# A change to a kernel

A Trainium2 kernel in raw Bass for eight cores. Each change is traced through the code before it is run; then its result is given, and at the end why.

## The inputs

From the reference program:

~~~python
D_MODEL = 1024
BATCH = 16
SEQ = 2048
DEPTH = 2
A_HEADS = 8
A_NOPE = 64
A_ROPE = 32
A_V = 64
A_Q_LORA = 256
A_KV_LORA = 128
ROPE_THETA = 10000.0
Q_BLOCK = 128
B_HEADS = 8
B_HEAD_DIM = 64
B_GROUPS = ((128, 1), (512, 4), (2048, 16))
C_HEADS = 8
C_KV_HEADS = 2
C_HEAD_DIM = 64
C_RADIUS = 128
N_BUCKETS = 32
MAX_DISTANCE = 1024
D_FF_DENSE = 2816
N_EXPERTS = 8
TOP_K = 2
D_FF_EXPERT = 3584
N_BRANCH = 3
EPS = 1e-6
NEG_INF = -1e30
A_COLS = A_Q_LORA + A_KV_LORA + A_ROPE
B_COLS = 3 * B_HEADS * B_HEAD_DIM
C_COLS = (C_HEADS + 2 * C_KV_HEADS) * C_HEAD_DIM
G_COLS = N_BRANCH * D_MODEL
IN_COLS = A_COLS + B_COLS + C_COLS + G_COLS
kernel_name = 'hybrid_gated_mla_dilated_swa_moe_encoder'
def setup_inputs(seed: int = 0) -> dict:
    key = jax.random.key(seed)
    ks = iter(jax.random.split(key, 32))
    n_dense = (DEPTH + 1) // 2
    n_moe = DEPTH // 2
    L = DEPTH
    def nrm(shape, scale):
        return jax.random.normal(next(ks), shape, jnp.float32) * scale
    def gain(shape):
        return 1.0 + nrm(shape, 0.05)
    return {
        'x': nrm((BATCH, SEQ, D_MODEL), 1.0),
        'norm1_g': gain((L, D_MODEL)),
        'w_in': nrm((L, D_MODEL, IN_COLS), D_MODEL ** -0.5),
        'q_norm_g': gain((L, A_Q_LORA)),
        'w_uq': nrm((L, A_Q_LORA, A_HEADS * (A_NOPE + A_ROPE)), A_Q_LORA ** -0.5),
        'kv_norm_g': gain((L, A_KV_LORA)),
        'w_ukv': nrm((L, A_KV_LORA, A_HEADS * (A_NOPE + A_V)), A_KV_LORA ** -0.5),
        'sink_logit': nrm((L, C_HEADS), 0.5),
        'rel_bias': nrm((N_BUCKETS, B_HEADS + C_HEADS), 0.5),
        'w_branch_a': nrm((L, A_HEADS * A_V, D_MODEL), (A_HEADS * A_V) ** -0.5),
        'w_branch_b': nrm((L, B_HEADS * B_HEAD_DIM, D_MODEL), (B_HEADS * B_HEAD_DIM) ** -0.5),
        'w_branch_c': nrm((L, C_HEADS * C_HEAD_DIM, D_MODEL), (C_HEADS * C_HEAD_DIM) ** -0.5),
        'w_out': nrm((L, D_MODEL, D_MODEL), D_MODEL ** -0.5),
        'norm2_g': gain((L, D_MODEL)),
        'ffn_w_gate': nrm((n_dense, D_MODEL, D_FF_DENSE), D_MODEL ** -0.5),
        'ffn_w_up': nrm((n_dense, D_MODEL, D_FF_DENSE), D_MODEL ** -0.5),
        'ffn_w_down': nrm((n_dense, D_FF_DENSE, D_MODEL), D_FF_DENSE ** -0.5),
        'router_w': nrm((n_moe, D_MODEL, N_EXPERTS), D_MODEL ** -0.5),
        'exp_w_gate': nrm((n_moe, N_EXPERTS, D_MODEL, D_FF_EXPERT), D_MODEL ** -0.5),
        'exp_w_up': nrm((n_moe, N_EXPERTS, D_MODEL, D_FF_EXPERT), D_MODEL ** -0.5),
        'exp_w_down': nrm((n_moe, N_EXPERTS, D_FF_EXPERT, D_MODEL), D_FF_EXPERT ** -0.5),
        'final_g': gain((D_MODEL,)),
    }
~~~

## The kernel

This version passes the check below. Parts that the changes do not touch are left out, as marked.

~~~python
import math
from contextlib import ExitStack
import numpy as np
import concourse.bass as bass
import concourse.mybir as mybir
from concourse.bass_utils import run_bass_kernel_spmd
F32 = mybir.dt.float32
BF16 = mybir.dt.bfloat16
I32 = mybir.dt.int32
AF = mybir.ActivationFunctionType
ALU = mybir.AluOpType
AX = mybir.AxisListType
S = 2048
D = 1024
KC = 8
NT = 4
TW = 512
NL = 2
A_COLS = 416
B0 = 416
C0 = 1952
G0 = 2720
IN_COLS = 5792
# ... lines 24 to 33 stand in the diff
ENGS = ["pe", "act", "dve", "pool", "sp"]
SEM_ROLL = 24000
ARENA_GROUPS = ("Y", "A")
NG = DFE // 512
NTOK = NSEQ * S
BLK = 512
NBLK = NTOK * 2 // BLK + NE - 1
NPAD = NBLK - NTOK * 2 // BLK
# ... lines 42 to 50 stand in the diff
        self.sem = prog._new_sem("s_" + name)
        self.count = 0
class Prog:
    def __init__(self, nc, stack):
# ... lines 55 to 67 left out
    def _new_sem(self, name):
        s = self.stack.enter_context(self.nc.semaphore(name))
        self.sems.append(s)
        return len(self.sems) - 1
    def _deps(self, eng, reads, writes):
        deps = []
        for k in reads:
            st = self.state.get(k)
# ... lines 76 to 90 left out
        waits = []
        for tok, kind in deps:
# ... lines 93 to 96 left out
            key = (eng, semid)
# ... lines 98 to 100 left out
            waits.append((semid, val))
# ... lines 102 to 133 left out
    def op(self, eng, fn, reads=(), writes=()):
        waits = self._deps(eng, reads, writes)
        if self.eng_cnt[eng] >= SEM_ROLL:
            self.nroll += 1
            self.eng_sem[eng] = self._new_sem("e_%s_%d" % (eng, self.nroll))
            self.eng_cnt[eng] = 0
        self.eng_cnt[eng] += 1
        tok = (self.eng_sem[eng], self.eng_cnt[eng], eng, False)
        self.ops[eng].append((fn, waits, self.eng_sem[eng], 1))
        self._update(tok, reads, writes)
    def dma(self, eng, fn, slot, reads=(), writes=()):
        waits = self._deps(eng, reads, writes)
        slot.count += 16
        tok = (slot.sem, slot.count, eng, True)
        self.ops[eng].append((fn, waits, slot.sem, 16))
        self._update(tok, reads, writes)
    def wait_all(self, eng, keys):
        waits = self._deps(eng, keys, ())
        self.ops[eng].append((None, waits, None, 0))
# ... lines 153 to 179 left out
def _t5_bucket(rel):
    nb = 16
    max_exact = 8
    ret = np.where(rel > 0, nb, 0)
    n = np.abs(rel)
    nf = np.maximum(n, 1).astype(np.float32)
    large = max_exact + (np.log(nf / np.float32(max_exact)) / np.float32(math.log(1024 / max_exact))
                         * np.float32(nb - max_exact)).astype(np.int32)
    large = np.minimum(large, nb - 1)
    return ret + np.where(n < max_exact, n, large)
def _const_tables():
    half = 16
    inv = (np.float32(10000.0) ** (-np.arange(half, dtype=np.float32) / np.float32(half))).astype(np.float32)
    ang = np.arange(S, dtype=np.float32)[:, None] * inv[None, :]
    cos = np.cos(ang).astype(np.float32).T
    sin = np.sin(ang).astype(np.float32).T
    rope = np.ones((128, S), np.float32)
    rope[64:80] = cos
# ... lines 198 to 214 stand in the diff
    nc = bass.Bass("TRN2", target_bir_lowering=False)
    def din(name, shape, dt=F32):
        return nc.dram_tensor(name, list(shape), dt, kind="ExternalInput").ap()
    x_d = din("x", [nseq, S, D])
    w_in_d = din("w_in", [NL, D, IN_COLS])
# ... lines 220 to 245 left out
    ebf_d = [nc.dram_tensor("ebf%d" % i, [NE * NG * 128, 4096], BF16, kind="Internal").ap() for i in range(3)]
    tab_d = nc.dram_tensor("tab", [TROWS // 4, 8], I32, kind="Internal").ap()
    tab_rows = bass.AP(tab_d.tensor, 0, [[2, TROWS], [1, 2]])
    xres_d = nc.dram_tensor("xres", [XROWS, D], F32, kind="Internal").ap()
# ... lines 250 to 255 stand in the diff
    with ExitStack() as st:
        P = Prog(nc, st)
        def sb(name, shape, dt):
            return st.enter_context(nc.sbuf_tensor(name, list(shape), dt))
        xT = sb("xT", [128, KC, S], F32)
        hT = sb("hT", [128, KC, S], BF16)
        arena = sb("arena", [128, 49152], BF16)
        wx = sb("wx", [128, 7168], BF16)
        ident = sb("ident", [128, 128], F32)
        onesb = sb("onesb", [128, 128], BF16)
        cst = sb("cst", [128, 8], F32)
        csum = sb("csum", [128, 8], F32)
        gains = sb("gains_sb", [128, 40], F32)
# ... lines 269 to 275 stand in the diff
            return arena[:, off:off + 2 * n].bitcast(F32)
        slots = {}
        def slot(name):
            if name not in slots:
                slots[name] = Slot(P, name)
            return slots[name]
        PSK = [("PS", i) for i in range(8)]
        def mm(out, lhsT, rhs, start, stop, reads, writes):
            P.op("pe", lambda e: e.matmul(out, lhsT=lhsT, rhs=rhs, start=start, stop=stop), reads, writes)
        def tr(out, in_, reads, writes):
            P.op("pe", lambda e: e.transpose(out, in_, ident[:]), reads, writes)
        def act(out, in_, func, reads, writes, scale=None, bias=None, accum=None):
            kw = {}
            if accum is not None:
                kw["accum_out"] = accum
            if scale is not None:
                kw["scale"] = scale
            if bias is not None:
                kw["bias"] = bias
            P.op("act", lambda e: e.activation(out=out, in_=in_, func=func, **kw), reads, writes)
        def cp(eng, out, in_, reads, writes):
            if eng == "act":
                P.op("act", lambda e: e.activation(out=out, in_=in_, func=AF.Copy), reads, writes)
            else:
                P.op(eng, lambda e: e.tensor_copy(out=out, in_=in_), reads, writes)
        def tt(out, in0, in1, op, reads, writes, eng="dve"):
            P.op(eng, lambda e: e.tensor_tensor(out=out, in0=in0, in1=in1, op=op), reads, writes)
        def ts(out, in0, s1, op0, reads, writes, s2=None, op1=None, eng="dve"):
            if op1 is None:
                P.op(eng, lambda e: e.tensor_scalar(out=out, in0=in0, scalar1=s1, scalar2=None, op0=op0), reads, writes)
            else:
                P.op(eng, lambda e: e.tensor_scalar(out=out, in0=in0, scalar1=s1, scalar2=s2, op0=op0, op1=op1),
                     reads, writes)
# ... lines 309 to 311 left out
        def recip(out, in_, reads, writes):
            P.op("dve", lambda e: e.reciprocal(out=out, in_=in_), reads, writes)
        def memset(eng, ap, val, writes):
            P.op(eng, lambda e: e.memset(ap, val), (), writes)
        def dma(eng, out, in_, sl, reads, writes):
            P.dma(eng, lambda e: e.dma_start(out=out, in_=in_), sl, reads, writes)
# ... lines 318 to 326 left out
        def precast(n):
            for _ in range(n):
                if precast_todo:
                    w, r = precast_todo.pop(0)
                    src = exp_src[w][r * 128:(r + 1) * 128, :].rearrange("p (a c) -> (p a) c", c=2048)
                    dst = ebf_d[w][r * 128:(r + 1) * 128, :].rearrange("p (a c) -> (p a) c", c=2048)
                    dma("pool", dst, src, slot("pre"), [], [("D", "ebf", w, r)])
# ... lines 334 to 338 left out
        memset("dve", cst[:, 0:1], EPS, [("C", "cst")])
        dma("sp", ident[:], c_ident_d, slot("ident"), [], [("C", "ident")])
        dma("sp", gains[:], gains_d, slot("gains"), [], [("C", "gains")])
        dma("sp", qg[:], qg_d, slot("qg"), [], [("C", "qg")])
# ... lines 343 to 353 stand in the diff
        for j in range(GW // 512):
            mm(ps[6][0:16, :], rb_sb[0:32, :], oh_sb[0:32, j * 512:(j + 1) * 512], True, True,
               [("A", "oh"), ("A", "rb")], [PSK[6]])
            act(gexp_sb[0:16, j * 512:(j + 1) * 512], ps[6][0:16, :], AF.Exp, [PSK[6]], [("A", "gexp", j)])
# ... lines 358 to 363 stand in the diff
        Qb = [cv(U + i * 2048, 2048) for i in range(2)]
        Kb = [cv(U + 4096 + i * 2048, 2048) for i in range(2)]
        Vb = [cv(U + 8192 + i * 2048, 2048).rearrange("p (b c) -> p b c", b=16) for i in range(2)]
        Pt = [cv(U + 12288 + i * 512, 512) for i in range(3)] + [cv(U + 14848, 512)]
        SB = [0, 1, 2, 7]
        rd = cv(U + 13824, 512, F32)
        dtmp = cv(U + 14848, 512, F32)
        R = U + 15872
# ... lines 372 to 376 left out
        def rmsnorm_tile(t, gcol, out_fn, out_keys_fn, nbank):
# ... lines 378 to 385 left out
            for kc in range(KC):
                stt(out_fn(kc), xT[:, kc, tsl], gains[:, gcol + kc:gcol + kc + 1], rstd, ALU.mult, ALU.mult,
                    [("X", kc, t), ("A", "rstd"), ("C", "gains")], out_keys_fn(kc))
        def norm_to_h(gcol):
# ... lines 390 to 396 stand in the diff
            chunk = ychunk0 + h // 2
            DEPTH = 3
            fillers = list(fillers)
# ... lines 400 to 406 stand in the diff
            queue = []
            fdone = [0]
# ... lines 409 to 420 stand in the diff
                pb_, pkb, pqt, first, last = queue.pop(0)
                ob = 3 + (pqt % 2)
                mm(ps[ob][:, :], V[:, pkb, :], Pt[pb_], first, last, [("A", "Pt", pb_), vkey], [PSK[ob]])
                if last:
                    finalize(pqt)
            for si, (qt, kb, first, last) in enumerate(steps):
# ... lines 427 to 439 stand in the diff
                while fdone[0] < nfill and fdone[0] * total_steps < (si + 1) * nfill:
                    fillers[fdone[0]]()
                    fdone[0] += 1
            while queue:
# ... lines 444 to 447 left out
        def mixer_a(l):
# ... lines 449 to 455 left out
            Wq = cv(R, 2048).rearrange("p (k h c) -> p k h c", k=2, h=8)
            Wkv = cv(R + 2048, 1024)
            Wa = cv(R + 3072, 3072).rearrange("p (k c) -> p k c", k=8)
            Wkpe = cv(R + 6144, 1024).rearrange("p (k c) -> p k c", k=8)
            win = w_in_d[l].rearrange("(k p) c -> p k c", p=128)
            memset("pool", Vb[0][:, :, 64:128], 1.0, [("A", "V", 0)])
            memset("pool", Vb[1][:, :, 0:64], 1.0, [("A", "V", 1)])
            dma("sp", rope, c_rope_d, slot("rope"), [], [("Y", "rope")])
            dma("pool", Wa, win[:, :, 0:384], slot("Wa"), [], [("A", "Wa")])
# ... lines 465 to 470 stand in the diff
                dma("pool", Wq[:, kc, :, 96:112], wuq[:, kc, :, 80:96], slot("Wq"), [], [("A", "Wq")])
                dma("pool", Wq[:, kc, :, 112:128], wuq[:, kc, :, 64:80], slot("Wq"), [], [("A", "Wq")])
            dma("pool", Wkv, w_ukv_d[l], slot("Wkv"), [], [("A", "Wkv")])
            for t in range(NT):
                tsl = slice(t * TW, (t + 1) * TW)
                hk = [("H", kc, t) for kc in range(KC)]
                for c in range(3):
                    for kc in range(KC):
                        mm(ps[c][:, :], Wa[:, kc, c * 128:(c + 1) * 128], hT[:, kc, tsl], kc == 0, kc == KC - 1,
                           [("A", "Wa"), hk[kc]], [PSK[c]])
                for kc in range(KC):
# ... lines 482 to 487 stand in the diff
                act(sdA[:, 0, :], ps[4][:, :], AF.Sqrt, [PSK[4], ("C", "cst")], [("Y", "sdA", 0)], scale=1.0 / 256, bias=cst[:, 0:1])
                act(sdA[:, 1, :], ps[5][:, :], AF.Sqrt, [PSK[5], ("C", "cst")], [("Y", "sdA", 1)], scale=1.0 / 128, bias=cst[:, 0:1])
                recip(sdA[:, 0, :], sdA[:, 0, :], [("Y", "sdA", 0)], [("Y", "sdA", 0)])
                recip(sdA[:, 1, :], sdA[:, 1, :], [("Y", "sdA", 1)], [("Y", "sdA", 1)])
# ... lines 492 to 502 left out
            def proj_chunks(h):
                hb = h % 2
                voff = 64 if hb else 0
                chunks = []
                def mk_t(t):
                    def f():
                        tsl = slice(t * TW, (t + 1) * TW)
                        for kc in range(2):
                            mm(ps[5][:, :], Wq[:, kc, h, :], qnT[:, kc, tsl], kc == 0, kc == 1,
                               [("A", "Wq"), ("Y", "qnT", kc, t)], [PSK[5]])
                        tt(Qb[hb][:, tsl], ps[5][:, :], rope[:, tsl], ALU.mult, [PSK[5], ("Y", "rope")], [("A", "Q", hb, t)])
                        mm(ps[5][0:64, :], Wkv[:, h * 128:h * 128 + 64], kvnT[:, tsl], True, True,
                           [("A", "Wkv"), ("Y", "kvnT", t)], [PSK[5]])
                        cp(EVAC, Kb[hb][0:64, tsl], ps[5][0:64, :], [PSK[5]], [("A", "K", hb, t)])
                    return f
                def mk_v(half):
                    def f():
                        bank = 6
                        pv = ps[bank][:, :].rearrange("p (b c) -> p b c", b=8)
                        for j in range(8):
                            tb = half * 8 + j
                            mm(pv[:, j, :], kvnT[:, tb * 128:(tb + 1) * 128], Wkv[:, h * 128 + 64:h * 128 + 128], True, True,
                               [("A", "Wkv"), ("Y", "kvnT", tb // 4)], [PSK[bank]])
                        cp(EVAC, Vb[hb][:, half * 8:half * 8 + 8, voff:voff + 64], pv, [PSK[bank]], [("A", "V", hb)])
                    return f
                for t in range(NT):
                    chunks.append(mk_t(t))
                for half in range(2):
                    chunks.append(mk_v(half))
                return chunks
            for c in proj_chunks(0):
# ... lines 534 to 658 stand in the diff
            Wg = [wx[:, i * 2048:(i + 1) * 2048].rearrange("p (k c) -> p k c", k=8) for i in range(2)]
            Wbr = [wx[:, 4096 + i * 1024:4096 + (i + 1) * 1024].rearrange("p (k c) -> p k c", k=4) for i in range(2)]
            gsb = [wx[:, 6144 + i * 512:6144 + (i + 1) * 512] for i in range(2)]
            win = w_in_d[l].rearrange("(k p) c -> p k c", p=128)
            n = 0
            m = 0
            for cp in range(4):
                for b in range(3):
                    wi = n % 2
                    n += 1
                    col = G0 + b * 1024 + cp * 256
# ... lines 670 to 1007 left out
        def finish():
# ... lines 1009 to 1016 left out
            nb = NTOK // 128
# ... lines 1018 to 1026 left out
        for s in range(nseq):
            fence()
            xs = [cv(i * 2048, 1024, F32) for i in range(2)]
            for tb in range(16):
                bi = tb % 2
                dma("sp", xs[bi], x_d[s, tb * 128:(tb + 1) * 128, :], slot("xs%d" % bi), [], [("A", "xs", bi)])
                for half in range(2):
                    bank = (2 * tb + half) % 2
                    pv = ps[bank][:, :].rearrange("p (k c) -> p k c", k=4)
                    for k4 in range(4):
                        kc = half * 4 + k4
                        tr(pv[:, k4, :], xs[bi][:, kc * 128:(kc + 1) * 128], [("A", "xs", bi), ("C", "ident")], [PSK[bank]])
                    cp("act" if half == 0 else "dve", xT[:, half * 4:half * 4 + 4, tb * 128:(tb + 1) * 128], pv, [PSK[bank]],
                       [("X", half * 4 + k4, tb // 4) for k4 in range(4)])
            for l in range(NL):
                base = l * 10
# ... lines 1043 to 1054 stand in the diff
                if dbg == ("y", s, l):
                    dma("sp", dbg_d, arena[:, 0:24576], slot("dbg"), [("Y", "dump")], [("D", "dbg")])
                    fence()
                if stop >= base + 5:
# ... lines 1059 to 1071 left out
        P.wait_all("sp", final_keys)
        P.emit()
    return nc
class KeyList(tuple):
    pass
# ... lines 1077 to 1085 left out
    rope, oh, mult, ident = _const_tables()
# ... lines 1087 to 1107 left out
    tab = np.zeros((TROWS, 2), np.int32)
# ... lines 1109 to 1135 left out
~~~

## The check

Each version is built for the chip and then run in the instruction-level simulator with its race detector on. The run must end, and the outputs must be finite and agree with the reference within bounds. A version can fail by a data race, a semaphore race, a deadlock, NaN or inf, wrong values, a read of memory that it has not written, or a refusal by the build. The simulator fills memory that was never written with NaN and refuses most reads of bytes that still belong to an earlier tile.

## Change 1, to the kernel above

~~~diff
--- before.py
+++ after.py
@@ -24,10 +24,7 @@
 DFF = 2816
 NE = 8
 DFE = 3584
-GW = 3072
-D0 = 1536
-HW = 2945
-HWP = 2946
+GW = 2048
 EPS = 1e-6
 NCORES = 8
 NSEQ = 2
@@ -42,9 +39,6 @@
 TROWS = NE * NTOK + NPAD * BLK
 XROWS = NTOK + BLK
 RC_W8, RC_I, RC_B, RC_EO, RC_GP, RC_P = 0, 8, 16, 40, 48, 56
-TAB_ENG = "dve"
-QK_REP = 1
-KR_BC = 128
 EVAC = "dve"
 class Slot:
     def __init__(self, prog, name):
@@ -198,17 +192,14 @@
     rope[80:96] = cos
     rope[96:112] = -sin
     rope[112:128] = sin
-    delta = np.arange(GW, dtype=np.int64) - D0
-    bk = _t5_bucket(delta.astype(np.int32))
-    oh = np.zeros((32, GW), np.float32)
-    oh[bk, np.arange(GW)] = 1.0
-    ad = np.abs(delta)
-    mb = ((ad <= 64).astype(np.float32) + ((delta % 4 == 0) & (ad <= 256)).astype(np.float32)
-          + ((delta % 16 == 0) & (ad <= 1024)).astype(np.float32))
-    mc = (ad <= 128).astype(np.float32)
-    mult = np.zeros((16, GW), np.float32)
-    mult[:8] = mb[None]
-    mult[8:] = mc[None]
+    delta = np.arange(512, dtype=np.int64) - 256
+    oh = np.zeros((32, 4, 512), np.float32)
+    mult = np.zeros((16, 4, 512), np.float32)
+    for g, (dil, rad) in enumerate(((1, 64), (4, 64), (16, 64), (1, 128))):
+        oh[_t5_bucket((delta * dil).astype(np.int32)), g, np.arange(512)] = 1.0
+        (mult[:8] if g < 3 else mult[8:])[:, g] = (np.abs(delta) <= rad)[None]
+    oh = oh.reshape(32, GW)
+    mult = mult.reshape(16, GW)
     ident = np.eye(128, dtype=np.float32)
     return rope, oh, mult, ident
 def build(nseq=NSEQ, dbg=None, stop=99, do_tables=True, xp=0, flags=()):
@@ -250,6 +241,9 @@
     h2_d = nc.dram_tensor("h2", [XROWS, D], BF16, kind="Internal").ap()
     out_flat = bass.AP(out_d.tensor, 0, [[D, nseq * S], [1, D]])
     gtab_d = nc.dram_tensor("gtab", [16, GW], BF16, kind="Internal").ap()
+    tabb_d = nc.dram_tensor("tabb", [128, 8 * 640], BF16, kind="Internal").ap()
+    tabc_d = nc.dram_tensor("tabc", [128, 8 * 384], BF16, kind="Internal").ap()
+    vb_d = nc.dram_tensor("vb", [S, 768], BF16, kind="Internal").ap()
     dbg_d = None
     if dbg is not None:
         dbg_d = nc.dram_tensor("dbg", [128, 12 * S], BF16, kind="ExternalOutput").ap()
@@ -269,7 +263,8 @@
         qg = sb("qg_sb", [128, 4], F32)
         kvg = sb("kvg_sb", [128, 2], F32)
         esink = sb("esink", [128, 16], F32)
-        ps = [st.enter_context(nc.psum_tensor("ps%d" % i, [128, 512], F32)) for i in range(8)]
+        psall = st.enter_context(nc.psum_tensor("ps", [128, 4096], F32))
+        ps = [psall[:, i * 512:(i + 1) * 512] for i in range(8)]
         def cv(off, n, dt=BF16):
             if dt == BF16:
                 return arena[:, off:off + n]
@@ -343,11 +338,11 @@
         dma("sp", kvg[:], kvg_d, slot("kvg"), [], [("C", "kvg")])
         dma("sp", esink[:], sinkb_d, slot("esink"), [], [("C", "esink0")])
         act(esink[:], esink[:], AF.Exp, [("C", "esink0")], [("C", "esink")])
-        oh_sb = cv(0, 3072, F32)
-        mult_sb = cv(6144, 3072, F32)
-        gexp_sb = cv(12288, 3072, F32)
-        gw_sb = cv(18432, 3072, BF16)
-        rb_sb = cv(22016, 16, F32)
+        oh_sb = cv(0, GW, F32)
+        mult_sb = cv(4096, GW, F32)
+        gexp_sb = cv(8192, GW, F32)
+        gw_sb = cv(12288, GW, BF16)
+        rb_sb = cv(14336, 16, F32)
         dma("sp", oh_sb[0:32, :], c_oh_d, slot("oh"), [], [("A", "oh")])
         dma("sp", mult_sb[0:16, :], c_mult_d, slot("mult"), [], [("A", "mult")])
         dma("sp", rb_sb[0:32, :], rel_bias_d, slot("rb"), [], [("A", "rb")])
@@ -358,6 +353,29 @@
             tt(gw_sb[0:16, j * 512:(j + 1) * 512], gexp_sb[0:16, j * 512:(j + 1) * 512],
                mult_sb[0:16, j * 512:(j + 1) * 512], ALU.mult, [("A", "gexp", j), ("A", "mult")], [("A", "gw", j)])
         dma("sp", gtab_d, gw_sb[0:16, :], slot("gtab"), [("A", "gw", j) for j in range(GW // 512)], [("D", "gtab")])
+        tbw = [cv(14400 + i * 384, 384) for i in range(4)]
+        tbb = cv(16000, 5120).rearrange("p (h c) -> p h c", h=8)
+        tbc = cv(21120, 3072).rearrange("p (h c) -> p h c", h=8)
+        n = 0
+        for h in range(8):
+            for g in range(4):
+                ti = n % 4
+                n += 1
+                row = (h + 8 * (g == 3)) * GW + g * 512 + 256
+                if g == 0:
+                    src = bass.AP(gtab_d.tensor, row - 191, [[1, 128], [1, 256]])
+                    dma("sp", tbw[ti][:, 0:256], src, slot("tbw%d" % ti), [("D", "gtab")], [("A", "tbw", ti, r) for r in range(4)])
+                    view = tbw[ti][:, 255::-1].rearrange("p (a r) -> p r a", r=4)
+                    out = tbb[:, h, 0:256].rearrange("p (r a) -> p r a", r=4)
+                else:
+                    w, off, back = ((256, 256, 191), (128, 512, 127), (384, 0, 255))[g - 1]
+                    src = bass.AP(gtab_d.tensor, row - back, [[1, 128], [1, w]])
+                    dma("sp", tbw[ti][:, 0:w], src, slot("tbw%d" % ti), [("D", "gtab")], [("A", "tbw", ti, r) for r in range(4)])
+                    view = tbw[ti][:, w - 1::-1]
+                    out = (tbc if g == 3 else tbb)[:, h, off:off + w]
+                cp("dve", out, view, [("A", "tbw", ti, r) for r in range(4)], [("A", "tb", h, g)])
+        dma("sp", tabb_d, cv(16000, 5120), slot("tabb"), [("A", "tb", h, g) for h in range(8) for g in range(3)], [("D", "tabb")])
+        dma("sp", tabc_d, cv(21120, 3072), slot("tabc"), [("A", "tb", h, 3) for h in range(8)], [("D", "tabc")])
         fence()
         yT = arena[:, 0:24576].rearrange("p (c s) -> p c s", c=12)
         U = 24576
@@ -390,7 +408,7 @@
             for t in range(NT):
                 tsl = slice(t * TW, (t + 1) * TW)
                 rmsnorm_tile(t, gcol, lambda kc: hT[:, kc, tsl], lambda kc: [("H", kc, t)], 2 + (t % 2))
-        def attention(Q, K, V, Kr, lo, hi, table, tkey, scale, sinkcol, h, qkeys, kkeys, vkey, ychunk0, fillers=()):
+        def attention(Q, K, V, scale, h, qkeys, kkeys, vkey, ychunk0, fillers=()):
             parity = h % 2
             nr = slice(64, 128) if parity else slice(0, 64)
             dr = slice(0, 64) if parity else slice(64, 128)
@@ -400,7 +418,7 @@
             nfill = len(fillers)
             steps = []
             for qt in range(NT):
-                kbs = [kb for kb in range(16) if lo <= kb - 4 * qt <= hi]
+                kbs = range(16)
                 for i, kb in enumerate(kbs):
                     steps.append((qt, kb, i == 0, i == len(kbs) - 1))
             total_steps = len(steps)
@@ -409,12 +427,7 @@
             def finalize(qt):
                 qsl = slice(qt * TW, (qt + 1) * TW)
                 ob = 3 + (qt % 2)
-                if sinkcol is not None:
-                    ts(rd[nr, :], ps[ob][dr, :], esink[dr, sinkcol:sinkcol + 1], ALU.add,
-                       [PSK[ob], ("C", "esink")], [("A", "rd")])
-                    recip(rd[nr, :], rd[nr, :], [("A", "rd")], [("A", "rd")])
-                else:
-                    recip(rd[nr, :], ps[ob][dr, :], [PSK[ob]], [("A", "rd")])
+                recip(rd[nr, :], ps[ob][dr, :], [PSK[ob]], [("A", "rd")])
                 tt(yT[nr, chunk, qsl], ps[ob][nr, :], rd[nr, :], ALU.mult, [PSK[ob], ("A", "rd")],
                    [("Y", chunk, qt, parity)])
             def pv_one():
@@ -427,13 +440,9 @@
                 qsl = slice(qt * TW, (qt + 1) * TW)
                 b = si % 4
                 sb_ = SB[b]
-                mm(ps[sb_][:, :], K[0:Kr, kb * 128:(kb + 1) * 128], Q[0:Kr, qsl], True, True,
+                mm(ps[sb_][:, :], K[:, kb * 128:(kb + 1) * 128], Q[:, qsl], True, True,
                    _flat([qkeys[qt], kkeys[kb // 4]]), [PSK[sb_]])
                 act(Pt[b], ps[sb_][:, :], AF.Exp, [PSK[sb_]], [("A", "Pt", b)], scale=scale)
-                if table is not None:
-                    u0 = D0 + 128 * (kb - 4 * qt)
-                    tt(Pt[b], Pt[b], table[:, u0:u0 - 512:-1], ALU.mult, [("A", "Pt", b), tkey], [("A", "Pt", b)],
-                       eng=TAB_ENG)
                 queue.append((b, kb, qt, first, last))
                 if len(queue) > DEPTH:
                     pv_one()
@@ -465,6 +474,11 @@
             dma("pool", Wkpe[:, :, 0:96], win[:, :, 320:416], slot("Wkpe"), [], [("A", "Wkpe")])
             dma("pool", Wkpe[:, :, 96:112], win[:, :, 400:416], slot("Wkpe"), [], [("A", "Wkpe")])
             dma("pool", Wkpe[:, :, 112:128], win[:, :, 384:400], slot("Wkpe"), [], [("A", "Wkpe")])
+            Wvb = wx[:, 0:4096].rearrange("p (k c) -> p k c", k=8)
+            vst = [wx[:, 4096 + i * 768:4864 + i * 768] for i in range(2)]
+            for i in range(2):
+                memset("pool", vst[i].rearrange("p (q c) -> p q c", q=4)[:, :, 64:128], 1.0, [("W", "vst1", i)])
+            dma("pool", Wvb, win[:, :, B0 + 1024:B0 + 1536], slot("Wvb"), [], [("W", "Wvb")])
             wuq = w_uq_d[l].rearrange("(k p) (h c) -> p k h c", p=128, h=8)
             for kc in range(2):
                 dma("pool", Wq[:, kc, :, 0:96], wuq[:, kc, :, :], slot("Wq"), [], [("A", "Wq")])
@@ -482,6 +496,15 @@
                     mm(ps[3][:, :], Wkpe[:, kc, :], hT[:, kc, tsl], kc == 0, kc == KC - 1, [("A", "Wkpe"), hk[kc]], [PSK[3]])
                 for c in range(3):
                     act(sqA[:, c, :], ps[c][:, :], AF.Square, [PSK[c]], [("Y", "sqA", c)])
+                for tb in range(4 * t, 4 * t + 4):
+                    vi = tb % 2
+                    for kc in range(KC):
+                        mm(ps[6 + vi][:, :], hT[:, kc, tb * 128:(tb + 1) * 128], Wvb[:, kc, :], kc == 0, kc == KC - 1,
+                           [("W", "Wvb"), hk[kc]], [PSK[6 + vi]])
+                    cp("act", vst[vi].rearrange("p (q x c) -> p q x c", q=4, x=3)[:, :, 0::2, :],
+                       ps[6 + vi].rearrange("p (q w c) -> p q w c", q=4, w=2), [PSK[6 + vi]], [("W", "vst", vi)])
+                    dma("sp", vb_d[tb * 128:(tb + 1) * 128, :], vst[vi], slot("vst%d" % vi),
+                        [("W", "vst", vi), ("W", "vst1", vi)], [("D", "vb", tb)])
                 for c in range(2):
                     mm(ps[4][:, :], onesb[:], sqA[:, c, :], c == 0, c == 1, [("Y", "sqA", c), ("C", "onesb")], [PSK[4]])
                 mm(ps[5][:, :], onesb[:], sqA[:, 2, :], True, True, [("Y", "sqA", 2), ("C", "onesb")], [PSK[5]])
@@ -534,125 +557,267 @@
                 c()
             for h in range(8):
                 hb = h % 2
-                attention(Qb[hb], Kb[hb], Vb[hb], 128, -100, 100, None, None, 96.0 ** -0.5, None, h,
+                attention(Qb[hb], Kb[hb], Vb[hb], 96.0 ** -0.5, h,
                           [("A", "Q", hb, t) for t in range(NT)],
                           [KeyList([("A", "K", hb, t), ("A", "Kpe", hb, t, 0), ("A", "Kpe", hb, t, 1)]) for t in range(NT)],
                           ("A", "V", hb), 0, fillers=proj_chunks(h + 1) if h + 1 < 8 else ())
-        def load_table(hidx, buf, tb_ap):
-            if xp == 1:
-                return
-            src = bass.AP(gtab_d.tensor, hidx * GW, [[1, 128], [1, HW]])
-            dma("sp", tb_ap, src, slot("tab%d" % buf), [("D", "gtab")], [("A", "tab", buf)])
         def mixer_b(l):
-            Wb = cv(R, 1536).rearrange("p (k c) -> p k c", k=8)
-            tabs = [cv(R + 1536 + i * HWP, HW) for i in range(2)]
+            Vp = [cv(U + i * 9216, 9216).rearrange("p (o b c) -> p o b c", o=3, b=16) for i in range(2)]
+            Kp = [cv(U + 18432 + i * 2048, 2048) for i in range(2)]
+            Pb = [cv(U + 22528 + i * 512, 512) for i in range(4)]
+            Qp = [cv(16384 + i * 2176, 2176) for i in range(2)]
+            tabs = [cv(20736 + i * 1280, 1280).rearrange("p (h c) -> p h c", h=2) for i in range(2)]
+            Wqk = [wx[:, i * 5120:i * 5120 + 2048].rearrange("p (k c) -> p k c", k=8) for i in range(2)]
+            rdb = [wx[:, 2048 + i * 1024:3072 + i * 1024].bitcast(F32) for i in range(2)]
             win = w_in_d[l].rearrange("(k p) c -> p k c", p=128)
-            def proj_chunks(h):
-                hb = h % 2
-                voff = 64 if hb else 0
-                chunks = []
-                def c_load():
-                    for w in range(3):
-                        c0 = B0 + w * 512 + h * 64
-                        dma("pool", Wb[:, :, w * 64:(w + 1) * 64], win[:, :, c0:c0 + 64], slot("Wb"), [], [("A", "Wb")])
-                    precast(3 if h else 0)
-                    load_table(h, hb, tabs[hb])
-                chunks.append(c_load)
-                def mk_qk(t, w, dst, nm):
+            for i in range(2):
+                memset("pool", Qp[i][:, 0:64], 0.0, [("A", "Qz", i)])
+                memset("pool", Qp[i][:, 2112:2176], 0.0, [("A", "Qz", i)])
+            vbk = [("D", "vb", tb) for tb in range(16)]
+            def load_pair(pp):
+                i = pp % 2
+                for w in range(2):
+                    c0 = B0 + w * 512 + pp * 128
+                    dma("pool", Wqk[i][:, :, w * 128:(w + 1) * 128], win[:, :, c0:c0 + 128], slot("Wqk%d" % i), [], [("W", "Wqk", i, w)])
+                dma("sp", tabs[i].rearrange("p h c -> p (h c)"), tabb_d[:, pp * 1280:(pp + 1) * 1280], slot("tabl%d" % i), [("D", "tabb")], [("Y", "tabs", i)])
+                for r in range(4):
+                    for o in range(3):
+                        if o == 0:
+                            src = bass.AP(vb_d.tensor, r * 512 * 768 + pp * 192, [[768, 128], [128 * 768, 4], [1, 192]])
+                        elif o == 1:
+                            src = bass.AP(vb_d.tensor, r * 768 + pp * 192, [[4 * 768, 128], [512 * 768, 4], [1, 192]])
+                        else:
+                            src = bass.AP(vb_d.tensor, r * 768 + pp * 192, [[16 * 768, 128], [4 * 768, 4], [1, 192]])
+                        dma("sp", Vp[i][:, o, r * 4:r * 4 + 4, :], src, slot("Vp%d_%d" % (i, o)), vbk, [("A", "Vp", i, o, r)])
+            def proj_units(pp):
+                i = pp % 2
+                units = []
+                def mk(w, t):
                     def f():
                         tsl = slice(t * TW, (t + 1) * TW)
                         for kc in range(KC):
-                            mm(ps[5][0:64, :], Wb[:, kc, w * 64:(w + 1) * 64], hT[:, kc, tsl], kc == 0, kc == KC - 1,
-                               [("A", "Wb"), ("H", kc, t)], [PSK[5]])
-                        cp(EVAC, dst[hb][0:64, tsl], ps[5][0:64, :], [PSK[5]], [("A", nm, hb, t)])
-                    return f
-                def mk_v(half, j):
-                    def f():
-                        bank = 6
-                        pv = ps[bank][:, :].rearrange("p (b c) -> p b c", b=8)
-                        tb = half * 8 + j
-                        for kc in range(KC):
-                            mm(pv[:, j, :], hT[:, kc, tb * 128:(tb + 1) * 128], Wb[:, kc, 128:192], kc == 0, kc == KC - 1,
-                               [("A", "Wb"), ("H", kc, tb // 4)], [PSK[bank]])
-                        if j == 7:
-                            cp(EVAC, Vb[hb][:, half * 8:half * 8 + 8, voff:voff + 64], pv, [PSK[bank]], [("A", "V", hb)])
+                            mm(ps[7][:, :], Wqk[i][:, kc, w * 128:(w + 1) * 128], hT[:, kc, tsl], kc == 0, kc == KC - 1,
+                               [("W", "Wqk", i, w), ("H", kc, t)], [PSK[7]])
+                        if w == 0:
+                            dst = Qp[i][:, 64:2112].rearrange("p (r a) -> p r a", r=4)[:, :, t * 128:(t + 1) * 128]
+                            cp("dve", dst, ps[7].rearrange("p (a r) -> p r a", r=4), [PSK[7]], [("A", "Q", i, t)])
+                        else:
+                            cp("dve", Kp[i][:, tsl], ps[7], [PSK[7]], [("A", "K", i, t)])
                     return f
                 for t in range(NT):
-                    chunks.append(mk_qk(t, 0, Qb, "Q"))
-                    chunks.append(mk_qk(t, 1, Kb, "K"))
-                for half in range(2):
-                    for j in range(8):
-                        chunks.append(mk_v(half, j))
-                return chunks
+                    for w in range(2):
+                        units.append(mk(w, t))
+                return units
+            def head_steps(h):
+                i = (h // 2) % 2
+                rows = slice(64 * (h % 2), 64 * (h % 2) + 64)
+                vc = slice(64 * (h % 2), 64 * (h % 2) + 128)
+                tab = tabs[i][:, h % 2, :]
+                Q, K, V = Qp[i], Kp[i], Vp[i]
+                steps = []
+                for r in range(4):
+                    qk = []
+                    pv = []
+                    for m in range(4):
+                        c0 = r * 512 + m
+                        qk.append((slice(m * 128, m * 128 + 128), K[rows, r + 4 * m:r + 4 * m + 2033:16], Q[rows, 64 + c0:64 + c0 + 509:4]))
+                        pv.append((2, V[:, 2, r * 4 + m, vc], r, slice(m, m + 509, 4), slice(m * 128, m * 128 + 128), m == 0))
+                    steps.append((qk, tab[:, 512:640].unsqueeze(1).broadcast_to([128, 4, 128]), 4, pv))
+                for r in range(4):
+                    for j2 in range(2):
+                        qk = []
+                        pv = []
+                        for k in range(2):
+                            j = 2 * j2 + k
+                            lo = max(0, 128 * j - 64)
+                            hi = min(512, 128 * j + 192)
+                            p0 = k * 256 - (128 * j - 64)
+                            q0 = 64 + r * 512 + 128 * j - 64
+                            qk.append((slice(k * 256, k * 256 + 256), K[rows, 512 * j + r:512 * j + r + 509:4], Q[rows, q0:q0 + 256]))
+                            pv.append((1, V[:, 1, r * 4 + j, vc], r, slice(lo, hi), slice(p0 + lo, p0 + hi), False))
+                        steps.append((qk, tab[:, 256:512].unsqueeze(1).broadcast_to([128, 2, 256]), 2, pv))
+                for k2 in range(8):
+                    qk = []
+                    pv = []
+                    for k in range(2):
+                        kb = 2 * k2 + k
+                        a0 = 32 * kb - 16
+                        lo = max(0, a0)
+                        hi = min(512, a0 + 64)
+                        qv = bass.AP(Q.tensor, Q[rows, 64 + a0:64 + a0 + 1].offset, [list(Q[rows, 0:1].ap[0]), [512, 4], [1, 64]])
+                        qk.append((slice(k * 256, k * 256 + 256), K[rows, kb * 128:(kb + 1) * 128], qv))
+                        for r in range(4):
+                            p0 = k * 256 + r * 64 - a0
+                            pv.append((0, V[:, 0, kb, vc], r, slice(lo, hi), slice(p0 + lo, p0 + hi), False))
+                    steps.append((qk, tab[:, 0:256].unsqueeze(1).broadcast_to([128, 2, 256]), 2, pv))
+                return steps
+            def finalize(h):
+                nr = slice(64 * (h % 2), 64 * (h % 2) + 64)
+                dr = slice(64 - 64 * (h % 2), 128 - 64 * (h % 2))
+                chunk = 4 + h // 2
+                for r in range(4):
+                    rd_ = rdb[r % 2]
+                    act(rd_[nr, :], ps[r][dr, :], AF.Ln, [PSK[r]], [("W", "rdb", r % 2)])
+                    act(rd_[nr, :], rd_[nr, :], AF.Exp, [("W", "rdb", r % 2)], [("W", "rdb", r % 2)], scale=-1.0)
+                    tt(yT[nr, chunk, r::4], ps[r][nr, :], rd_[nr, :], ALU.mult, [PSK[r], ("W", "rdb", r % 2)],
+                       [("Y", chunk, r, h % 2)])
+            queue = []
+            def pv_one():
+                h, b, pv, last = queue.pop(0)
+                i = (h // 2) % 2
+                for n_, (o, v, r, oc, pc, first) in enumerate(pv):
+                    mm(ps[r][:, oc], v, Pb[b][:, pc], first, last and n_ >= len(pv) - 4,
+                       [("A", "Pb", b)] + [("A", "Vp", i, o, x) for x in range(4)], [PSK[r]])
+                if last:
+                    finalize(h)
+            load_pair(0)
+            for f in proj_units(0):
+                f()
+            n = 0
+            for h in range(8):
+                i = (h // 2) % 2
+                if h % 2 == 0 and h < 6:
+                    load_pair(h // 2 + 1)
+                    precast(6)
+                    units = proj_units(h // 2 + 1)
+                steps = head_steps(h)
+                mine = units[:4] if h % 2 == 0 else units[4:]
+                if h >= 6:
+                    mine = []
+                qkk = [("A", "Q", i, t) for t in range(NT)] + [("A", "K", i, t) for t in range(NT)] + [("A", "Qz", i)]
+                for si, (qk, tab, nb, pv) in enumerate(steps):
+                    b = n % 4
+                    sbk = 4 + n % 3
+                    n += 1
+                    for (oc, kk, qq) in qk:
+                        mm(ps[sbk][:, oc], kk, qq, True, True, qkk, [PSK[sbk]])
+                    act(Pb[b], ps[sbk][:, :], AF.Exp, [PSK[sbk]], [("A", "Pb", b)], scale=0.125)
+                    pvw = Pb[b].rearrange("p (n c) -> p n c", n=nb)
+                    tt(pvw, pvw, tab, ALU.mult, [("A", "Pb", b), ("Y", "tabs", i)], [("A", "Pb", b)])
+                    queue.append((h, b, pv, si == len(steps) - 1))
+                    if len(queue) > 3:
+                        pv_one()
+                    if mine and si in (2, 4, 9, 14):
+                        mine.pop(0)()
+            while queue:
+                pv_one()
+        def mixer_c(l):
+            Vc = cv(U, 3072).rearrange("p (b c) -> p b c", b=16)
+            Kc = cv(U + 3072, 2048)
+            Qc = [cv(U + 5120 + i * 2304, 2304) for i in range(2)]
+            Pc = [cv(U + 9728 + i * 768, 768) for i in range(4)]
+            tabs = cv(U + 12800, 3072).rearrange("p (h c) -> p h c", h=8)
+            rdc = [cv(U + 15872 + i * 1024, 512, F32) for i in range(2)]
+            Wkv = cv(U + 17920, 2048).rearrange("p (k c) -> p k c", k=8)
+            Wq = [cv(U + 19968 + i * 1024, 1024).rearrange("p (k c) -> p k c", k=8) for i in range(2)]
+            win = w_in_d[l].rearrange("(k p) c -> p k c", p=128)
+            memset("pool", Vc[:, :, 64:128], 1.0, [("A", "ones")])
             for i in range(2):
-                memset("pool", Qb[i][64:128, :], 0.0, [("A", "Qz", i)])
-                memset("pool", Kb[i][64:128, :], 0.0, [("A", "Kz", i)])
-            for c in proj_chunks(0):
-                c()
-            for h in range(8):
-                hb = h % 2
-                attention(Qb[hb], Kb[hb], Vb[hb], KR_BC, -8, 11, tabs[hb] if xp in (0, 3) else None, ("A", "tab", hb), 0.125, None, h,
-                          [KeyList([("A", "Q", hb, t), ("A", "Qz", hb)]) for t in range(NT)],
-                          [KeyList([("A", "K", hb, t), ("A", "Kz", hb)]) for t in range(NT)],
-                          ("A", "V", hb), 4, fillers=proj_chunks(h + 1) if h + 1 < 8 else ())
-        def mixer_c(l):
-            Wcq = cv(R, 512).rearrange("p (k c) -> p k c", k=8)
-            Wckv = cv(R + 512, 1024).rearrange("p (k c) -> p k c", k=8)
-            tabs = [cv(R + 1536 + i * HWP, HW) for i in range(2)]
-            win = w_in_d[l].rearrange("(k p) c -> p k c", p=128)
-            def proj_kv(g):
-                ck = C0 + 512 + g * 64
-                cvv = C0 + 640 + g * 64
-                dma("pool", Wckv[:, :, 0:64], win[:, :, ck:ck + 64], slot("Wckv"), [], [("A", "Wckv")])
-                dma("pool", Wckv[:, :, 64:128], win[:, :, cvv:cvv + 64], slot("Wckv"), [], [("A", "Wckv")])
-                for t in range(NT):
-                    tsl = slice(t * TW, (t + 1) * TW)
+                memset("pool", Qc[i][:, 0:128], 0.0, [("A", "Qz", i)])
+                memset("pool", Qc[i][:, 2176:2304], 0.0, [("A", "Qz", i)])
+            dma("act", cv(U + 12800, 3072), tabc_d, slot("tabl"), [("D", "tabc")], [("A", "tabs")])
+            dma("pool", Wkv, win[:, :, C0 + 512:C0 + 768], slot("Wkvc"), [], [("A", "Wkvc")])
+            def load_q(q):
+                for w in range(2):
+                    c0 = C0 + (q + 4 * w) * 64
+                    dma("pool", Wq[q % 2][:, :, w * 64:(w + 1) * 64], win[:, :, c0:c0 + 64], slot("Wcq%d" % (q % 2)), [], [("A", "Wcq", q % 2, w)])
+            def proj_q(q):
+                i = q % 2
+                def mk(t):
+                    def f():
+                        for kc in range(KC):
+                            mm(ps[7][:, :], Wq[i][:, kc, :], hT[:, kc, t * TW:(t + 1) * TW], kc == 0, kc == KC - 1,
+                               [("A", "Wcq", i, 0), ("A", "Wcq", i, 1), ("H", kc, t)], [PSK[7]])
+                        cp("dve", Qc[i][:, 128 + t * TW:128 + (t + 1) * TW], ps[7][:, :], [PSK[7]], [("A", "Q", i, t)])
+                    return f
+                return [mk(t) for t in range(NT)]
+            def mk_k(t):
+                for kc in range(KC):
+                    mm(ps[6][:, :], Wkv[:, kc, 0:128], hT[:, kc, t * TW:(t + 1) * TW], kc == 0, kc == KC - 1,
+                       [("A", "Wkvc"), ("H", kc, t)], [PSK[6]])
+                cp("act", Kc[:, t * TW:(t + 1) * TW], ps[6][:, :], [PSK[6]], [("A", "K", t)])
+            def mk_v(b4):
+                bank = 4 + b4 % 2
+                for j in range(4):
+                    tb = 4 * b4 + j
                     for kc in range(KC):
-                        mm(ps[5][0:64, :], Wckv[:, kc, 0:64], hT[:, kc, tsl], kc == 0, kc == KC - 1,
-                           [("A", "Wckv"), ("H", kc, t)], [PSK[5]])
-                    cp(EVAC, Kb[g][0:64, tsl], ps[5][0:64, :], [PSK[5]], [("A", "K", g, t)])
-                for half in range(2):
-                    bank = 6
-                    pv = ps[bank][:, :].rearrange("p (b c) -> p b c", b=8)
-                    for j in range(8):
-                        tb = half * 8 + j
-                        for kc in range(KC):
-                            mm(pv[:, j, :], hT[:, kc, tb * 128:(tb + 1) * 128], Wckv[:, kc, 64:128], kc == 0, kc == KC - 1,
-                               [("A", "Wckv"), ("H", kc, tb // 4)], [PSK[bank]])
-                    cp(EVAC, Vb[0][:, half * 8:half * 8 + 8, 0:64], pv, [PSK[bank]], [("A", "V", 0)])
-                    cp("pool", Vb[1][:, half * 8:half * 8 + 8, 64:128], Vb[0][:, half * 8:half * 8 + 8, 0:64],
-                       [("A", "V", 0)], [("A", "V", 1)])
-            def projq_chunks(h):
-                hb = h % 2
-                cq = C0 + h * 64
-                chunks = []
-                def c_load():
-                    dma("pool", Wcq, win[:, :, cq:cq + 64], slot("Wcq"), [], [("A", "Wcq")])
-                    precast(2)
-                    load_table(8 + h, hb, tabs[hb])
-                chunks.append(c_load)
-                def mk_t(t):
-                    def f():
-                        tsl = slice(t * TW, (t + 1) * TW)
-                        for kc in range(KC):
-                            mm(ps[5][0:64, :], Wcq[:, kc, :], hT[:, kc, tsl], kc == 0, kc == KC - 1,
-                               [("A", "Wcq"), ("H", kc, t)], [PSK[5]])
-                        cp(EVAC, Qb[hb][0:64, tsl], ps[5][0:64, :], [PSK[5]], [("A", "Q", hb, t)])
-                    return f
-                for t in range(NT):
-                    chunks.append(mk_t(t))
-                return chunks
-            for g in range(2):
-                proj_kv(g)
-                for c in projq_chunks(4 * g):
-                    c()
-                for r in range(4):
-                    h = 4 * g + r
-                    hb = h % 2
-                    attention(Qb[hb], Kb[g], Vb[hb], KR_BC, -1, 4, tabs[hb], ("A", "tab", hb), 0.125, l * 8 + h, h,
-                              [KeyList([("A", "Q", hb, t), ("A", "Qz", hb)]) for t in range(NT)],
-                              [KeyList([("A", "K", g, t), ("A", "Kz", g)]) for t in range(NT)],
-                              ("A", "V", hb), 8, fillers=projq_chunks(h + 1) if r + 1 < 4 else ())
+                        mm(ps[bank][:, j * 128:(j + 1) * 128], hT[:, kc, tb * 128:(tb + 1) * 128], Wkv[:, kc, 128:256], kc == 0, kc == KC - 1,
+                           [("A", "Wkvc"), ("H", kc, b4)], [PSK[bank]])
+                cp("act", Vc[:, b4 * 4:b4 * 4 + 4, :].rearrange("p b (x c) -> p b x c", x=3)[:, :, 0::2, :],
+                   ps[bank].rearrange("p (b w c) -> p b w c", b=4, w=2), [PSK[bank]], [("A", "V", b4)])
+            load_q(0)
+            q0 = proj_q(0)
+            for t in range(NT):
+                mk_k(t)
+                q0[t]()
+                mk_v(t)
+            def finalize(h, t, bank, n):
+                nr = slice(64 * (h % 2), 64 * (h % 2) + 64)
+                ni = slice(64 * (h // 4), 64 * (h // 4) + 64)
+                di = slice(64 - 64 * (h // 4), 128 - 64 * (h // 4))
+                chunk = 8 + h // 2
+                col = l * 8 + h
+                rd_ = rdc[n % 2]
+                rk = ("A", "rdc", n % 2)
+                act(rd_[ni, :], ps[bank][di, :], AF.Ln, [PSK[bank], ("C", "esink")], [rk], bias=esink[di, col:col + 1])
+                act(rd_[ni, :], rd_[ni, :], AF.Exp, [rk], [rk], scale=-1.0)
+                tt(yT[nr, chunk, t * TW:(t + 1) * TW], ps[bank][ni, :], rd_[ni, :], ALU.mult, [PSK[bank], rk], [("Y", chunk, t, h % 2)])
+            queue = []
+            fin = [0]
+            def pv_one():
+                hi_, h, w, b, k2 = queue.pop(0)
+                for k in range(2):
+                    kb = 2 * k2 + k
+                    segs = []
+                    for qb in range(max(0, kb - 1), min(16, kb + 2)):
+                        if segs and segs[-1][0] // 4 == qb // 4:
+                            segs[-1][1] = qb + 1
+                        else:
+                            segs.append([qb, qb + 1])
+                    for (s0, s1) in segs:
+                        st_ = kb == 0 or (kb % 4 == 3 and s0 == kb + 1)
+                        bank = (hi_ * 4 + s0 // 4) % 3
+                        c0 = (s0 % 4) * 128
+                        p0 = k * 384 + (s0 - kb + 1) * 128
+                        n_ = (s1 - s0) * 128
+                        mm(ps[bank][:, c0:c0 + n_], Vc[:, kb, w * 64:w * 64 + 128], Pc[b][:, p0:p0 + n_], st_, kb == 15 or (kb % 4 == 0 and kb > 0 and s1 == kb),
+                           [("A", "Pc", b), ("A", "V", kb // 4), ("A", "ones")], [PSK[bank]])
+                    if kb % 4 == 0 and kb > 0 or kb == 15:
+                        t = (kb - 1) // 4
+                        finalize(h, t, (hi_ * 4 + t) % 3, fin[0])
+                        fin[0] += 1
+            n = 0
+            hi_ = 0
+            for q in range(4):
+                i = q % 2
+                units = []
+                if q < 3:
+                    load_q(q + 1)
+                    precast(4)
+                    units = proj_q(q + 1)
+                for w in range(2):
+                    h = q + 4 * w
+                    rows = slice(64 * w, 64 * w + 64)
+                    for k2 in range(8):
+                        b = n % 4
+                        sbk = 3 + 2 * (n % 2)
+                        n += 1
+                        for k in range(2):
+                            kb = 2 * k2 + k
+                            mm(ps[sbk + k][:, 0:384], Kc[rows, kb * 128:(kb + 1) * 128], Qc[i][rows, kb * 128:kb * 128 + 384], True, True,
+                               [("A", "K", kb // 4), ("A", "Qz", i)] + [("A", "Q", i, t) for t in range(NT)], [PSK[sbk + k]])
+                        sv = psall[:, sbk * 512:(sbk + 2) * 512].rearrange("p (k c) -> p k c", k=2)[:, :, 0:384]
+                        pvw = Pc[b].rearrange("p (k c) -> p k c", k=2)
+                        act(pvw, sv, AF.Exp, [PSK[sbk], PSK[sbk + 1]], [("A", "Pc", b)], scale=0.125)
+                        tt(pvw, pvw, tabs[:, h, :].unsqueeze(1).broadcast_to([128, 2, 384]), ALU.mult, [("A", "Pc", b), ("A", "tabs")], [("A", "Pc", b)])
+                        queue.append((hi_, h, w, b, k2))
+                        if len(queue) > 2:
+                            pv_one()
+                        if k2 in (3, 7) and units:
+                            units.pop(0)()
+                    hi_ += 1
+            while queue:
+                pv_one()
         def gate_phase(l):
             merged = cv(U, 16384).rearrange("p (c s) -> p c s", c=8)
             mtemp = cv(U + 16384, 4096, F32).rearrange("p (c s) -> p c s", c=2)
@@ -1043,12 +1208,15 @@
                 if stop >= base + 1:
                     norm_to_h(l * 16)
                     fence()
+                P.do_fence(("W",))
                 if stop >= base + 2:
                     mixer_a(l)
                     fence()
+                P.do_fence(("W",))
                 if stop >= base + 3:
                     mixer_b(l)
                     fence()
+                P.do_fence(("W",))
                 if stop >= base + 4:
                     mixer_c(l)
                     fence()
~~~

### Trace

1. Hunks in order.
- Constants: GW becomes 2048; D0, HW, HWP, TAB_ENG, KR_BC go.
- `_const_tables`: four 512-wide tables, centre 256, dilations 1, 4, 16, 1.
- New DRAM `tabb` [128,5120], `tabc` [128,3072], `vb` [2048,768].
- PSUM: one `psall` [128,4096], `ps[i]` as bank slices.
- Setup: buffers repacked; `tbw` (4 slots), `tbb`, `tbc`, stored to DRAM.
- `attention`: table and sink paths removed.
- `mixer_a`: `Wvb`, `vst` in `wx`, banks 6 and 7, stores to `vb_d`.
- `mixer_b`, `mixer_c` rewritten.
- Main loop: three `P.do_fence(("W",))`.

2. Setup layout, in bf16 elements: oh 0..4096, mult ..8192, gexp ..12288, gw ..14336, rb ..14368, tbw 14400..15936, tbb 16000..21120, tbc ..24192. The ranges are disjoint. The highest `gtab` read is h=7, g=3: 15·2048+1792−255+127+383 = 32767, the last element. The lowest is 256−191 = 65.

3. Table indices. After reversal, column c on partition p holds delta = p−c+(w−1−back): +64, +64, 0, +128 for g=0..3.
- g=0: key 128kb+p, query 4(32kb−16+a)+r = 128kb−64+(4a+r). Delta is p−c+64, which agrees.
- g=1: subsequence key 128j+p, query 128j−64+c, so delta is p−c+64.
- g=2: residue r+4m; `Qp` column 64+r·512+m+4c is token 16c+4m+r, delta p−c.
- g=3: `Qc` column 128kb+c is token 128kb+c−128, delta p−c+128.
Deltas stay within −255..255, inside each 512 block.

4. `tbw` semaphores: does a reload overlap the earlier load on `tbw%d`? The reload writes the keys that the `cp` reads, and that `cp` waited for the earlier load. One DMA per slot is in flight.

5. `vst`: wx 4096..4864 and 4864..5632. Layout per pair is [V even | ones | V odd], 192 wide; the memset fills 64:128, the copy with `0::2` fills the rest. The store reads both `vst` and `vst1` keys. The copy for tb+2 writes `("W","vst",vi)`, so it follows the store of tb. Banks 6 and 7 go through PSK. The Trainium skill, SBUF — State Buffer, allows a ScalarE PSUM read with later steps inside one partition.

6. `mixer_b` space. Vp U..U+18432, Kp ..U+22528, Pb ..U+24576 = 49152, exactly the arena's end. Qp 16384..20736 and tabs ..23296 lie in yT chunks 8 to 11, which only `mixer_c` writes later. Wqk[0] wx 0..2048, rdb 2048..4096, Wqk[1] 5120..7168. These alias `Wvb` and `vst`; `P.do_fence(("W",))` stands between. The bodies of `fence` and `do_fence` are left out.

7. V loads. o=0: token 512r+128b+p, block r·4+b = kb. o=1: token r+4p+512j, matching `K[rows, 512*j + r::4]`. o=2: token r+16p+4m. `vc` 0:128 gives [V|ones] for even heads and 64:192 gives [ones|V] for odd, matching `nr` and `dr`.

8. Accumulation in banks 0 to 3. Step r, m=0 has start: the Trainium skill, PSUM — Partial Sum Buffer, says this clears the bank's bits and that a strided output sets bits only on its own columns. So m=1..3 overwrite columns m::4, all 512 are written, and later steps add. Edge ranges: kb=0 gives lo 0, hi 48, p0 16; kb=15 gives lo 464, hi 512, with Q reads up to column 64+1536+527 = 2127, inside the zero pad. `finalize(h)` is traced in the `pv_one` just before the next head's first start, and PSK[r] orders them.

9. Late pops against `load_pair`. At h=2, `load_pair(2)` writes buffer i=0, last used by heads 0 and 1. The queue keeps three entries: `if len(queue) > 3: pv_one()`. So at the end of h=1, steps 17, 18, 19 of head 1 are still queued. They are the o=0 steps k2=5,6,7, reading `V[:, 0, kb, vc]` with kb 10..15 of Vp[0].

10. At the top of h=2 the code runs `load_pair(h // 2 + 1)` before any step. It traces `dma("sp", Vp[i][:, o, r*4:r*4+4, :], ...)` with i = 2 % 2 = 0, writing `("A","Vp",0,o,r)`. The three pending `pv_one` calls are traced afterwards, at si=0,1,2 of head 2. They read `("A","Vp",0,0,x)`, whose last writer is now pair 2's load. They wait for that load and multiply head 1's probabilities by head 5's values. The access is ordered, so it is no race. Head 1's contributions from keys 1280..2047 in the dilation-1 group use wrong V. The ones columns are unchanged, so the result is finite. The same happens at h=4, where `load_pair(3)` overwrites Vp[1] before head 3's last three steps. Both layers and all sequences are hit.

11. Do Qp, Kp and tabs share that fault? Their reads (QK matmuls, `tt`) are traced inside the step, before the queue, so head 1 has none pending. `Pb` slot b=n%4 is rewritten at step n, and step n−4 was popped at n−1.

12. Semaphores in `load_pair`. `slot("Wqk%d" % i)` carries two DMAs with separate keys: w=0 has token 16, w=1 has token 32. Unit `mk(0,0)` reads only `("W","Wqk",i,0)` and would wait for 16, while w=1 is issued right behind with no dependence between them. The Trainium skill, DMA: Bandwidth & Descriptors, states that with two DMAs in flight on one semaphore, the later one's engine completions can fill the earlier count. Likewise `Vp%d_%d` has four DMAs; readers list all four keys, the last with token 64. `Wcq` readers list both keys, the last with token 32. The passing `Wb` loads shared one key, so their readers needed the total. Whether `_deps` or `emit` raises a DMA wait to the slot's full count is in lines left out (76 to 133, 153 to 179). The printed `tok = (slot.sem, slot.count, eng, True)` gives 16 for the first matmul of `proj_units(0)`, which different increments can meet.

13. `mixer_c`, briefly. Regions end at U+22016. Score banks are 3,4 and 5,6; output banks are (hi_·4+t)%3; the q projection (`proj_q`) uses bank 7. Tile 1 starts at kb=3 (segs [2,4],[4,5], s0=4), and on a chip later matmuls overwrite or add per bit. Tile 0 is finalized at kb=4 after [3,4]. The next head's tile 0 takes bank (4hi_+4)%3, that of tile 1, finalized at kb=8. `Vc` is loaded once, so late pops are safe. The sink enters as the Ln bias on partitions `di` while the output is on `ni`. Ln inputs are positive sums.

14. Weighing. Step 10 gives wrong values on every schedule, seen only at the final comparison. Step 12 comes earlier, at the first projection of `mixer_b` in layer 0: a wait for 16 on `Wqk0` with two unordered DMAs feeding it. As printed, that wait is ambiguous whenever it is reached, and would stop the run first. The forecast is a semaphore race, with wrong values as the outcome if the omitted lines lift that wait to 32.

Verdict before the run: it fails with a semaphore race (chance of passing: 4 in 100).

### Result

The version failed with a semaphore race.

~~~text
SemaphoreRace: Pool (I-79842) waits for semaphore $131 s_Wqk0 >= 16, which can be met by Pool (I-79832) (incremented it to 16) and also by Pool (I-79833) (incremented it to 32): on hardware the wait may pass after either.
~~~

## Why change 1 failed

Another version passed the same check. Against the failing version (the hunks that bear on the fault; one other is left out):

~~~diff
--- before.py
+++ after.py
@@ -578,8 +578,10 @@
                 i = pp % 2
                 for w in range(2):
                     c0 = B0 + w * 512 + pp * 128
-                    dma("pool", Wqk[i][:, :, w * 128:(w + 1) * 128], win[:, :, c0:c0 + 128], slot("Wqk%d" % i), [], [("W", "Wqk", i, w)])
+                    dma("pool", Wqk[i][:, :, w * 128:(w + 1) * 128], win[:, :, c0:c0 + 128], slot("Wqk%d_%d" % (i, w)), [], [("W", "Wqk", i, w)])
                 dma("sp", tabs[i].rearrange("p h c -> p (h c)"), tabb_d[:, pp * 1280:(pp + 1) * 1280], slot("tabl%d" % i), [("D", "tabb")], [("Y", "tabs", i)])
+            def load_v(pp):
+                i = pp % 2
                 for r in range(4):
                     for o in range(3):
                         if o == 0:
@@ -588,7 +590,7 @@
                             src = bass.AP(vb_d.tensor, r * 768 + pp * 192, [[4 * 768, 128], [512 * 768, 4], [1, 192]])
                         else:
                             src = bass.AP(vb_d.tensor, r * 768 + pp * 192, [[16 * 768, 128], [4 * 768, 4], [1, 192]])
-                        dma("sp", Vp[i][:, o, r * 4:r * 4 + 4, :], src, slot("Vp%d_%d" % (i, o)), vbk, [("A", "Vp", i, o, r)])
+                        dma("sp", Vp[i][:, o, r * 4:r * 4 + 4, :], src, slot("Vp%d_%d_%d" % (i, o, r)), vbk, [("A", "Vp", i, o, r)])
             def proj_units(pp):
                 i = pp % 2
                 units = []
@@ -671,6 +673,7 @@
                 if last:
                     finalize(h)
             load_pair(0)
+            load_v(0)
             for f in proj_units(0):
                 f()
             n = 0
@@ -697,6 +700,8 @@
                     queue.append((h, b, pv, si == len(steps) - 1))
                     if len(queue) > 3:
                         pv_one()
+                    if si == 4 and h % 2 == 0 and h < 6:
+                        load_v(h // 2 + 1)
                     if mine and si in (2, 4, 9, 14):
                         mine.pop(0)()
             while queue:
@@ -720,7 +725,7 @@
             def load_q(q):
                 for w in range(2):
                     c0 = C0 + (q + 4 * w) * 64
-                    dma("pool", Wq[q % 2][:, :, w * 64:(w + 1) * 64], win[:, :, c0:c0 + 64], slot("Wcq%d" % (q % 2)), [], [("A", "Wcq", q % 2, w)])
+                    dma("pool", Wq[q % 2][:, :, w * 64:(w + 1) * 64], win[:, :, c0:c0 + 64], slot("Wcq%d_%d" % (q % 2, w)), [], [("A", "Wcq", q % 2, w)])
             def proj_q(q):
                 i = q % 2
                 def mk(t):
~~~

`load_pair` issues two Pool DMAs on `slot("Wqk%d" % i)` under separate keys `("W", "Wqk", i, w)`, so nothing orders them. `Prog.dma` gives them tokens 16 and 32: I-79832 and I-79833.

The waiter is on Pool. After those loads the printed Pool stream has two `Wqk1` loads and six from `precast(6)`, 79834 to 79841. So I-79842 is likely the w=0 reload in `load_pair(2)`, waiting for its key's earlier writer at 16.

The rule is in the message and in the Trainium skill, DMA: Bandwidth & Descriptors: with two DMAs in flight on one semaphore, the later one's increments can fill the earlier count. By the printed tokens, the matmuls of `mk(0, t)` depend on the same 16, so a chip could read partly landed Q weights (not run).

`slot("Wqk%d_%d" % (i, w))` cures it: one key per semaphore, one DMA in flight. `Vp` and `Wcq` get the same split; their readers and the reloads of `Wcq` likely held such partial waits (not run). The passing kernel's `Wb` and `Wq` loads shared one key, so the last writer's token was the full count.

The second fault, V of pair 2 replacing pair 0 under three queued steps, is absent from the passing version: `load_v` is traced at `si == 4`, after the pops at si 0, 1, 2.

The trace in hindsight. Step 12 decided it: two unordered DMAs on `Wqk0`, tokens 16 and 32. It named another waiter than the message. Step 14 placed the stop "at the first projection of `mixer_b`", a TensorE wait; the reported wait is Pool's I-79842, likely the reload in `load_pair(2)`. Step 12 looked at the readers of `Vp` and `Wcq` alone, for their last token, and did not examine reloads, which write one key each. Steps 12 and 14 rested on left-out lines of `_deps`; the result settles that a wait for 16 is emitted and not lifted to 32. Step 6 rested on the unprinted `do_fence`. Steps 9 and 10 recount correctly (steps 17 to 19, kb 10 to 15); their wrong values were not run.

To carry over. When a change splits one buffer key into several while their DMAs keep one semaphore, list every dependant of each key, later reloads as well as readers, and check that none waits for less than the total of the DMAs in flight, unless the uncounted ones are ordered after the wait or after the ones it counts.
